# A change to a kernel

A Trainium2 kernel in Tile for eight cores. Each change is traced through the code before it is run; then its result is given, and at the end why.

## The inputs

From the reference program:

~~~python
D_MODEL = 1024
BATCH = 1
SEQ = 2048
DEPTH = 1
N_MEM = 256
GLA_HEADS = 4
GLA_DK = D_MODEL // 16
GLA_DV = D_MODEL // 8
GLA_RANK = 16
GLA_GATE_NORM = 16.0
GLA_CHUNK = 64
SB_HEADS = 4
SB_DH = D_MODEL // 16
SB_BLOCK = 128
SB_GROUPS = 8
MEM_HEADS = 4
MEM_DH = D_MODEL // 16
GLA_QK_W = GLA_HEADS * GLA_DK
GLA_V_W = GLA_HEADS * GLA_DV
SB_W = SB_HEADS * SB_DH
MEM_W = MEM_HEADS * MEM_DH
D_MIX = GLA_V_W + SB_W + MEM_W
SPLIT_NAMES = ("gla_q", "gla_k", "gla_v", "gla_gate", "gla_alpha",
               "sb_q", "sb_k", "sb_v", "sb_gate", "mem_q", "mem_gate")
SPLIT_SIZES = (GLA_QK_W, GLA_QK_W, GLA_V_W, GLA_V_W, GLA_RANK,
               SB_W, SB_W, SB_W, SB_W, MEM_W, MEM_W)
D_IN = 3088
ALPHA = (2.0 * DEPTH) ** 0.25
BETA = (8.0 * DEPTH) ** -0.25
LN_EPS = 1e-5
RMS_EPS = 1e-6
kernel_name = "gla_stickbreaking_memxattn_deepnorm_hybrid"
_drawn_inputs = setup_float32
def setup_float32(seed: int = 0) -> dict:
    key = jax.random.key(0)
    ks = jax.random.split(key, 10)
    x = jax.random.normal(ks[0], (BATCH, SEQ, D_MODEL), jnp.float32)
    mem = jax.random.normal(ks[1], (BATCH, N_MEM, D_MODEL), jnp.float32)
    col_scale = np.full((D_IN,), D_MODEL ** -0.5, np.float32)
    off = 0
    for name, n in zip(SPLIT_NAMES, SPLIT_SIZES):
        if name in ("gla_v", "sb_v"):
            col_scale[off:off + n] *= BETA
        off += n
    w_in = jax.random.normal(ks[2], (DEPTH, D_MODEL, D_IN), jnp.float32) * jnp.asarray(col_scale)
    w_alpha2 = jax.random.normal(ks[3], (DEPTH, GLA_RANK, GLA_QK_W), jnp.float32) * GLA_RANK ** -0.5
    b_alpha = 0.1 * jax.random.normal(ks[4], (DEPTH, GLA_QK_W), jnp.float32)
    gla_norm_w = 1.0 + 0.02 * jax.random.normal(ks[5], (DEPTH, GLA_DV), jnp.float32)
    mkv_scale = np.concatenate([np.full((MEM_W,), D_MODEL ** -0.5, np.float32),
                                np.full((MEM_W,), D_MODEL ** -0.5 * BETA, np.float32)])
    w_mem_kv = jax.random.normal(ks[6], (DEPTH, D_MODEL, 2 * MEM_W), jnp.float32) * jnp.asarray(mkv_scale)
    w_out = jax.random.normal(ks[7], (DEPTH, D_MIX, D_MODEL), jnp.float32) * (D_MIX ** -0.5 * BETA)
    ln_g = 1.0 + 0.02 * jax.random.normal(ks[8], (DEPTH, D_MODEL), jnp.float32)
    ln_b = 0.02 * jax.random.normal(ks[9], (DEPTH, D_MODEL), jnp.float32)
    return {"x": x, "mem": mem, "w_in": w_in, "w_alpha2": w_alpha2, "b_alpha": b_alpha,
            "gla_norm_w": gla_norm_w, "w_mem_kv": w_mem_kv, "w_out": w_out,
            "ln_g": ln_g, "ln_b": ln_b}
def setup_float32(seed=0):
    import zlib
    import numpy as np
    out = dict(_drawn_inputs(seed))
    spreads = {}
    factors = {'mem': 6.657,
     'b_alpha': 6.255,
     'gla_norm_w': 43.02,
     'w_mem_kv': 5.744,
     'ln_g': 8.984,
     'ln_b': 8.555}
    for name, (base, spread) in spreads.items():
        noise = np.random.default_rng([zlib.crc32(name.encode()), seed]).standard_normal(out[name].shape)
        drawn = base * np.exp(spread * noise) if base else spread * noise
        out[name] = __import__('jax').numpy.asarray(drawn.astype(out[name].dtype))
    for name, factor in factors.items():
        out[name] = (out[name] * factor).astype(out[name].dtype)
    return out
def setup_inputs():
    return {k: jnp.asarray(v).astype(jnp.bfloat16) for k, v in setup_float32(0).items()}
~~~

## The kernel

This version passes the check below.

~~~python
import numpy as np
import ml_dtypes
import concourse.bass as bass
import concourse.tile as tile
from concourse import mybir
from concourse.libnrt import PhysicalAddress, get_dma_mask_from_physical, logical_to_physical_core_id
BF = mybir.dt.bfloat16
F32 = mybir.dt.float32
AF = mybir.ActivationFunctionType
OP = mybir.AluOpType
AX = mybir.AxisListType
GROUPS = [list(range(8))]
ALPHA = 2.0 ** 0.25
LN_EPS = 1e-5
RMS_EPS = 1e-6
NARM = 512
ECLAMP = 2.35e17
def input_shard_spec():
    return {}
def _tables():
    bf = ml_dtypes.bfloat16
    k = np.arange(128)[:, None]
    j = np.arange(128)[None, :]
    ident = (k == j).astype(np.float32)
    incl = (k >= j).astype(np.float32)
    comp = (k < j).astype(np.float32)
    rms = np.full((128, 128), 1.0 / 128.0, np.float32)
    tri64 = ((k % 64) <= np.arange(64)[None, :]).astype(np.float32)
    cb = np.concatenate([ident, incl, comp, rms, tri64], axis=1).astype(bf)
    tri = (k < j).astype(np.float32)
    one = np.ones((128, 128), np.float32)
    zero = np.zeros((128, 128), np.float32)
    pm = np.stack([np.concatenate([zero, tri], 1), np.concatenate([tri, one], 1)]).astype(bf)
    cf = np.zeros((2, 128, 8), np.float32)
    cf[:, :64, 0] = 1.0 / 16.0
    cf[:, 64:, 0] = -1.0 / 16.0
    cf[:, :64, 1] = np.log(0.125)
    cf[:, 64:, 2] = 1.0
    cf[1, :, 3] = 1.0
    cf[:, :, 4] = RMS_EPS
    cf[:, :, 5] = LN_EPS
    return cb, pm, cf
def kernel(tc, ins, outs):
    nc = tc.nc
    POOL = mybir.EngineType.Pool
    out = outs[0]
    cb_np, pm_np, cf_np = _tables()
    cb_d = nc.inline_tensor(cb_np, name="cb_tab")
    pm_d = nc.inline_tensor(pm_np, name="pm_tab")
    cf_d = nc.inline_tensor(cf_np, name="cf_tab")
    pid = nc.partition_id()
    par = pid % 2
    hd = pid // 2
    x3 = ins["x"].rearrange("o (b s r) c -> (o s) r b c", s=2, r=128)
    w_in = ins["w_in"][0].rearrange("(kt p) c -> p kt c", p=128)
    with (
        tc.sbuf_pool(name="c", bufs=1) as cp,
        tc.sbuf_pool(name="wk", bufs=1) as wp,
        tc.psum_pool(name="ps", bufs=4) as pp,
        tc.psum_pool(name="psz", bufs=1) as pz,
        tc.psum_pool(name="psr", bufs=1) as pr,
    ):
        nc.scalar.preload_act_table_set("natural_log_exp_and_others")
        cb = cp.tile([128, 576], BF, name="cb")
        cf = cp.tile([128, 8], F32, name="cf")
        pm = cp.tile([128, 2, 128], BF, name="pm")
        xr = cp.tile([128, 8, 1024], BF, name="xr", tag="big")
        wT1 = cp.tile([128, 8, 128], BF, name="wT1")
        wT2 = cp.tile([128, 8, 128], BF, name="wT2")
        wT3 = cp.tile([128, 8, 128], BF, name="wT3")
        wT4 = cp.tile([128, 8, 128], BF, name="wT4")
        wT5 = cp.tile([128, 8, 128], BF, name="wT5")
        wR = cp.tile([128, 8, 192], BF, name="wR")
        wkv = cp.tile([128, 8, 128], BF, name="wkv")
        memr = cp.tile([128, 2, 1024], BF, name="memr")
        wout = cp.tile([128, 8, 1024], BF, name="wout")
        wa2 = cp.tile([128, 128], BF, name="wa2")
        nwb = cp.tile([128, 1], BF, name="nwb")
        lngb = cp.tile([128, 2, 1024], BF, name="lngb")
        xres = [cp.tile([128, 1024], BF, name=f"xres{g}") for g in range(2)]
        zt = cp.tile([128, 512], BF, name="zt")
        nc.vector.memset(zt[:], 0.0)
        zero128 = zt[:, 0:128]
        warm = pp.tile([128, 512], F32, name="warm", tag="ps")
        for i in range(14):
            nc.tensor.matmul(warm[:], zero128, zt[:], start=True, stop=True)
        nc.vector.memset(wT5[:, :, 64:128], 0.0)
        nc.vector.memset(wa2[:], 0.0)
        rmask_t = cp.tile([128, 8, 64], F32, name="rmask")
        nc.vector.memset(rmask_t[:], 1.0)
        nc.vector.memset(rmask_t[:, :, 0:1], 0.0)
        def wl(eng, dst, base, n):
            eng.dma_start(out=dst, in_=w_in[:, :, bass.ds(base + hd * n, n)])
        def xl(i):
            nc.sync.dma_start(
                out=xr[:, 2 * i:2 * i + 2, :],
                in_=x3[bass.ds(par, 1), :, 2 * i:2 * i + 2, :].rearrange("s r b c -> (s r) b c"),
            )
        nc.scalar.dma_start(out=cb[:], in_=cb_d[:])
        xl(0)
        wl(nc.scalar, wT1[:, :, 0:64], 1552, 64)
        wl(nc.scalar, wT1[:, :, 64:128], 1808, 64)
        xl(1)
        wl(nc.scalar, wR[:, :, 0:64], 2064, 64)
        wl(nc.sync, wR[:, :, 64:192], 512, 128)
        xl(2)
        xl(3)
        wl(nc.sync, wT5[:, :, 0:64], 2576, 64)
        nc.sync.dma_start(out=wT5[:, :, 64:80], in_=w_in[:, :, 1536:1552])
        nc.gpsimd.dma_start(out=pm[:], in_=pm_d[bass.ds(par, 1), :, :].rearrange("s p (a c) -> (s p) a c", a=2))
        nc.gpsimd.dma_start(out=cf[:], in_=cf_d[bass.ds(par, 1), :, :].rearrange("s p c -> (s p) c"))
        for e in range(2):
            nc.gpsimd.dma_start(
                out=wa2[64:80, e * 64:e * 64 + 64], in_=ins["w_alpha2"][0][:, bass.ds(hd * 64, 64)]
            )
            nc.gpsimd.dma_start(
                out=wa2[96:97, e * 64:e * 64 + 64], in_=ins["b_alpha"][0:1, bass.ds(hd * 64, 64)]
            )
        nc.gpsimd.dma_start(out=nwb[:], in_=ins["gla_norm_w"][0].rearrange("(p o) -> p o", o=1))
        def loads_b():
            wl(nc.sync, wT4[:, :, 0:64], 2320, 64)
            wl(nc.sync, wT4[:, :, 64:128], 2832, 64)
            nc.sync.dma_start(out=memr[:], in_=ins["mem"][0].rearrange("(t p) c -> p t c", p=128))
            wkv_v = ins["w_mem_kv"][0].rearrange("(kt p) c -> p kt c", p=128)
            for e in range(2):
                nc.sync.dma_start(
                    out=wkv[:, :, e * 64:e * 64 + 64], in_=wkv_v[:, :, bass.ds(e * 256 + hd * 64, 64)]
                )
            wl(nc.sync, wT3[:], 1024, 128)
            wl(nc.sync, wT2[:, :, 0:64], 0, 64)
            wl(nc.sync, wT2[:, :, 64:128], 256, 64)
        def loads_c():
            wo = ins["w_out"][0]
            wouv = wout[:].rearrange("p (h t) c -> p h t c", t=2)
            nc.sync.dma_start(out=wouv[0:64, :, 1, :], in_=wo[512:768, :].rearrange("(h p) c -> p h c", p=64))
            nc.sync.dma_start(out=wouv[64:128, :, 1, :], in_=wo[768:1024, :].rearrange("(h p) c -> p h c", p=64))
            nc.sync.dma_start(out=wouv[:, :, 0, :], in_=wo[0:512, :].rearrange("(h p) c -> p h c", p=128))
            for g in range(2):
                xg = ins["x"][0][g * 1024:g * 1024 + 1024, :].rearrange("(a s j e) c -> s e a j c", a=4, s=2, j=16,
                                                                        e=8)
                for e in range(2):
                    nc.sync.dma_start(out=xres[g][e * 64:e * 64 + 64, :],
                                      in_=xg[e, bass.ds(pid, 1), :, :, :].rearrange("e a j c -> (e a) j c"))
            nc.sync.dma_start(out=lngb[:, 0, :], in_=ins["ln_g"][0:1, :].broadcast_to([128, 1024]))
            nc.sync.dma_start(out=lngb[:, 1, :], in_=ins["ln_b"][0:1, :].broadcast_to([128, 1024]))
        ident = cb[:, 0:128]
        incl = cb[:, 128:256]
        comp = cb[:, 256:384]
        rmsm = cb[:, 384:512]
        tri64 = cb[:, 512:576]
        sgn = cf[:, 0:1]
        lnq = cf[:, 1:2]
        indk = cf[:, 2:3]
        sv = cf[:, 3:4]
        reps = cf[:, 4:5]
        leps = cf[:, 5:6]
        rmask = rmask_t[:].rearrange("p a b -> p (a b)")
        xT = [cp.tile([128, 8, 512], BF, name=f"xT{i}") for i in range(2)]
        qk = [cp.tile([128, 512], BF, name=f"qk{i}") for i in range(2)]
        vown = [cp.tile([128, 4, 128], BF, name=f"vown{i}") for i in range(2)]
        gv = [cp.tile([128, 4, 128], BF, name=f"gv{i}") for i in range(2)]
        kall = [cp.tile([128, 2, 512], BF, name=f"kall{i}") for i in range(2)]
        vall = [cp.tile([128, 2, 4, 128], BF, name=f"vall{i}") for i in range(2)]
        mqa = [cp.tile([128, 512], BF, name=f"mqa{i}") for i in range(2)]
        gg = [cp.tile([128, 512], BF, name=f"gg{i}") for i in range(2)]
        sg = [cp.tile([128, 512], BF, name=f"sg{i}") for i in range(2)]
        AT = [cp.tile([128, 4, 128], BF, name=f"AT{i}") for i in range(2)]
        kda = [cp.tile([128, 4, 128], BF, name=f"kda{i}") for i in range(2)]
        kdb = [cp.tile([128, 4, 128], BF, name=f"kdb{i}") for i in range(2)]
        ks = [cp.tile([128, 512], BF, name=f"ks{i}") for i in range(2)]
        qk1 = [cp.tile([128, 512], BF, name=f"qk1{i}") for i in range(2)]
        UDown = [cp.tile([64, 516], F32, name=f"UDown{i}") for i in range(2)]
        UDall = [cp.tile([64, 2, 516], F32, name=f"UDall{i}") for i in range(2)]
        Ua = [cp.tile([64, 4, 128], F32, name=f"Ua{i}") for i in range(2)]
        dch = [cp.tile([64, 4, 2], F32, name=f"dch{i}") for i in range(2)]
        Sp = [cp.tile([64, 5, 128], F32, name=f"Sp{i}") for i in range(2)]
        Sa = [cp.tile([128, 4, 128], BF, name=f"Sa{i}") for i in range(2)]
        Sb = [cp.tile([128, 4, 128], BF, name=f"Sb{i}") for i in range(2)]
        kmT = cp.tile([128, 256], BF, name="kmT")
        vm = cp.tile([128, 2, 128], BF, name="vm")
        memT = cp.tile([128, 8, 256], BF, name="memT")
        mix = [[cp.tile([128, 8, 64], BF, name=f"mix{i}_{t}") for t in range(2)] for i in range(2)]
        mrx = [[cp.tile([128, 512], BF, name=f"mrx{i}_{t}") for t in range(2)] for i in range(2)]
        fout = [cp.tile([128, 1024], BF, name=f"fout{i}") for i in range(2)]
        for i in range(2):
            eng = nc.vector if i == 0 else nc.gpsimd
            for t in (vown[i][:, :, 64:128], kall[i][64:128, :, :], AT[i][:], kda[i][:], kdb[i][:],
                      ks[i][64:128, :], Sa[i][64:128], Sb[i][64:128]):
                eng.memset(t, 0.0)
            nc.gpsimd.memset(mqa[i][96:128, :], 0.0)
            nc.gpsimd.memset(mqa[i][96:97, :], 1.0)
        nc.gpsimd.memset(kmT[64:128, :], 0.0)
        nc.gpsimd.memset(vm[:, :, 0:64], 0.0)
        nc.gpsimd.memset(Sp[0][:, 0, :], 0.0)
        def psb():
            return pp.tile([128, 512], F32, name="ps", tag="ps")
        def psb16(shape):
            return pp.tile(shape, BF, name="ps16", tag="ps")
        def target(arm, r):
            ph = logical_to_physical_core_id(arm.logical - arm.logical % 8 + r, arm.node_id_4)
            pa = PhysicalAddress.from_phys(ph, node_id=arm.node_id_4)
            return dict(pid=pa.pnc, routing_id=pa.rid, dma_engine_mask=get_dma_mask_from_physical(int(arm) % 128, ph))
        ecount = [0]
        def evac(out_ap, in_ap):
            ecount[0] += 1
            if ecount[0] % 2:
                nc.vector.tensor_copy(out_ap, in_ap)
            else:
                nc.scalar.copy(out_ap, in_ap)
        def x_transposes(hf):
            for b in range(4):
                ps = psb16([128, 8, 128])
                for kt in range(8):
                    nc.tensor.transpose(ps[:, kt, :], xr[:, hf * 4 + b, kt * 128:kt * 128 + 128], ident)
                evac(xT[hf][:, :, b * 128:b * 128 + 128], ps[:])
        def projT(w, hf):
            ps = psb()
            for kt in range(8):
                nc.tensor.matmul(ps[:], w[:, kt, :], xT[hf][:, kt, :], start=kt == 0, stop=kt == 7)
                if kt % 2 and kt < 7:
                    yield
            return ps
        def proj_qk(hf):
            ps = yield from projT(wT1, hf)
            nc.vector.tensor_copy(qk[hf][:], ps[:])
        def proj_v(hf):
            for b2 in range(2):
                ps = pp.tile([128, 2, 192], F32, name="psv", tag="ps")
                for b in range(2):
                    blk = b2 * 2 + b
                    for kt in range(8):
                        nc.tensor.matmul(ps[:, b, :], xT[hf][:, kt, blk * 128:blk * 128 + 128], wR[:, kt, :],
                                         start=kt == 0, stop=kt == 7)
                nc.vector.tensor_copy(vown[hf][:, b2 * 2:b2 * 2 + 2, 0:64], ps[:, :, 0:64])
                nc.scalar.copy(gv[hf][:, b2 * 2:b2 * 2 + 2, :], ps[:, :, 64:192])
        def pair_exchange(pairs, n):
            with tc.collective(replica_groups=GROUPS, shared_outs=[d[:] for d, _ in pairs], sems=1,
                               alternate_barrier_sems=True) as cc:
                (rv,) = cc.sems
                for arm in tc.SwitchCoreId([POOL], n=NARM):
                    r = arm.logical % 8
                    for dst in (r, r ^ 1):
                        t = target(arm, dst)
                        for dt, src in pairs:
                            np_ = src.shape[0]
                            d = dt[0:np_, r % 2]
                            cc.remote_dma(d, src, remote_sem=rv, **t)
                cc.wait_inc(rv, 16 * 2 * len(pairs), acquire=[d[:] for d, _ in pairs])
        def kv_exchange(hf):
            pair_exchange([(kall[hf], qk[hf][64:128, :]), (vall[hf], vown[hf][:])], 2)
        def proj_mqa(hf):
            ps = yield from projT(wT5, hf)
            nc.scalar.copy(mqa[hf][0:96, :], ps[0:96, :])
            yield
        def gate(w, hf, dst):
            ps = yield from projT(w, hf)
            t = wp.tile([128, 512], F32, name="gt")
            nc.scalar.activation(t[:], ps[:], AF.Exp, scale=-1.0)
            nc.vector.tensor_scalar_min(t[:], t[:], ECLAMP)
            nc.scalar.activation(t[:], t[:], AF.Ln, bias=1.0)
            nc.scalar.activation(t[:], t[:], AF.Exp, scale=-1.0)
            nc.vector.tensor_tensor(dst[hf][:], ps[:], t[:], op=OP.mult)
            yield
        def mixmul(hf, t, psl, src, gt):
            nc.vector.tensor_tensor(mix[hf][t][psl].rearrange("p S i -> p i S"),
                                    src[psl].rearrange("p (i S) -> p i S", S=8),
                                    gt[hf][psl].rearrange("p (i S) -> p i S", S=8), op=OP.mult)
        def mem_kv():
            for t in range(2):
                ps = psb16([128, 8, 128])
                for kt in range(8):
                    nc.tensor.transpose(ps[:, kt, :], memr[:, t, kt * 128:kt * 128 + 128], ident)
                evac(memT[:, :, t * 128:t * 128 + 128], ps[:])
                yield
            ps = pp.tile([128, 256], F32, name="pskm", tag="ps")
            for kt in range(8):
                nc.tensor.matmul(ps[:], wkv[:, kt, :], memT[:, kt, :], start=kt == 0, stop=kt == 7)
            nc.vector.tensor_copy(kmT[0:64, :], ps[0:64, :])
            yield
            ps = pp.tile([128, 2, 128], F32, name="psvm", tag="ps")
            for t in range(2):
                for kt in range(8):
                    nc.tensor.matmul(ps[:, t, :], memT[:, kt, t * 128:t * 128 + 128], wkv[:, kt, :],
                                     start=kt == 0, stop=kt == 7)
            nc.vector.tensor_copy(vm[:, :, 64:128], ps[:, :, 64:128])
            yield
        def mem_s(hf):
            pn = wp.tile([128, 4, 256], BF, name="pn")
            for b2 in range(2):
                ps = pp.tile([128, 2, 256], F32, name="pss", tag="ps")
                for b in range(2):
                    blk = b2 * 2 + b
                    nc.tensor.matmul(ps[:, b, :], mqa[hf][:, blk * 128:blk * 128 + 128], kmT[:], start=True, stop=True)
                mx = wp.tile([128, 2], F32, name="mx", bufs=2)
                nc.vector.tensor_reduce(mx[:], ps[:], axis=AX.X, op=OP.max)
                nmx = wp.tile([128, 2], F32, name="nmx", bufs=2)
                nc.vector.tensor_scalar_mul(nmx[:], mx[:], -0.125)
                sm = wp.tile([128, 2], F32, name="sm", bufs=2)
                pe = wp.tile([128, 2, 256], BF, name="pe")
                for b in range(2):
                    nc.scalar.activation(pe[:, b, :], ps[:, b, :], AF.Exp, bias=nmx[:, b:b + 1], scale=0.125,
                                         accum_out=sm[:, b:b + 1])
                rs = wp.tile([128, 2], F32, name="rs", bufs=2)
                nc.vector.reciprocal(rs[:], sm[:])
                for b in range(2):
                    nc.vector.tensor_scalar_mul(pn[:, b2 * 2 + b, :], pe[:, b, :], rs[:, b:b + 1])
            return pn
        def mem_t(hf, pn):
            pT = pp.tile([128, 2, 512], BF, name="pT", tag="ps")
            for b in range(4):
                for t in range(2):
                    nc.tensor.transpose(pT[:, t, b * 128:b * 128 + 128], pn[:, b, t * 128:t * 128 + 128], ident)
            pTs = wp.tile([128, 2, 512], BF, name="pTs")
            nc.vector.tensor_copy(pTs[:], pT[:])
            return pTs
        def mem_o(hf, pTs):
            po = psb()
            for t in range(2):
                nc.tensor.matmul(po[:], vm[:, t, :], pTs[:, t, :], start=t == 0, stop=t == 1)
            mixmul(hf, 1, slice(64, 128), po, sg)
        def gla_a(hf):
            pl = psb()
            nc.tensor.matmul(pl[:], wa2[:], mqa[hf][:], start=True, stop=True)
            ax = wp.tile([128, 512], F32, name="ax")
            nc.scalar.activation(ax[:], pl[:], AF.Abs)
            m0 = wp.tile([128, 512], F32, name="m0")
            nc.vector.tensor_scalar_min(m0[:], pl[:], 0.0)
            nc.scalar.activation(ax[:], ax[:], AF.Exp, scale=-1.0)
            nc.scalar.activation(ax[:], ax[:], AF.Ln, bias=1.0)
            nc.vector.tensor_tensor(m0[:], m0[:], ax[:], op=OP.subtract)
            G = wp.tile([128, 8, 64], F32, name="G")
            Gf = G[:].rearrange("p a b -> p (a b)")
            nc.vector.tensor_tensor_scan(Gf, rmask, m0[:], 0.0, op0=OP.mult, op1=OP.add)
            Tk = wp.tile([128, 8, 1], F32, name="Tk", bufs=2)
            nc.vector.tensor_scalar_mul(Tk[:], G[:, :, 63:64], indk)
            D1 = wp.tile([128, 8, 64], F32, name="D1")
            nc.gpsimd.tensor_tensor(D1[:], G[:], Tk[:].broadcast_to([128, 8, 64]), op=OP.subtract)
            D2 = wp.tile([128, 8, 64], F32, name="D2")
            nc.gpsimd.tensor_tensor(D2[:], G[:], G[:, :, 31:32].broadcast_to([128, 8, 64]), op=OP.subtract)
            nc.vector.tensor_scalar(D2[:], D2[:], -640.0, 640.0, op0=OP.max, op1=OP.min)
            nc.scalar.activation(D1[:], D1[:], AF.Exp, scale=sgn, bias=lnq)
            nc.scalar.activation(D2[:], D2[:], AF.Exp, scale=sgn, bias=lnq)
            nc.scalar.activation(dch[hf][:].rearrange("p b t -> p (b t)"), G[0:64, :, 63], AF.Exp, scale=1.0 / 16.0)
            return D1, D2
        def gla_b(hf, D1, D2):
            ps = yield from projT(wT2, hf)
            E1 = D1[:].rearrange("p a b -> p (a b)")
            E2 = D2[:].rearrange("p a b -> p (a b)")
            nc.vector.tensor_tensor(qk1[hf][:], ps[:], E1, op=OP.mult)
            q2 = wp.tile([128, 512], BF, name="q2")
            nc.vector.tensor_tensor(q2[:], ps[:], E2, op=OP.mult)
            nc.gpsimd.tensor_copy(ks[hf][0:64, :], q2[64:128, :])
            return q2
        def gla_c(hf, q2):
            pA = pp.tile([128, 4, 128], F32, name="pA", tag="ps")
            for b in range(4):
                sl = slice(b * 128, b * 128 + 128)
                nc.tensor.matmul(pA[:, b, :], ks[hf][:, sl], q2[:, sl], start=True, stop=True)
            for e in range(2):
                pr_ = slice(e * 64, e * 64 + 64)
                nc.vector.tensor_tensor(
                    AT[hf][pr_, :, e * 64:e * 64 + 64], pA[pr_, :, e * 64:e * 64 + 64],
                    tri64[pr_, :].unsqueeze(1).broadcast_to([64, 4, 64]), op=OP.mult)
            pk = psb16([128, 4, 128])
            for b in range(4):
                nc.tensor.transpose(pk[:, b, :], qk1[hf][:, b * 128:b * 128 + 128], ident)
            nc.vector.tensor_copy(kda[hf][0:64, :, 0:64], pk[0:64, :, 64:128])
            nc.vector.tensor_copy(kdb[hf][64:128, :, 0:64], pk[64:128, :, 64:128])
        def gla_d(hf):
            pU = pp.tile([128, 4, 128], F32, name="pU", tag="ps")
            for b in range(4):
                nc.tensor.matmul(pU[:, b, :], kda[hf][:, b, :], gv[hf][:, b, :], start=True, stop=True)
            nc.vector.tensor_copy(Ua[hf][:], pU[0:64])
            pV = pp.tile([128, 4, 128], F32, name="pV", tag="ps")
            for b in range(4):
                nc.tensor.matmul(pV[:, b, :], kdb[hf][:, b, :], gv[hf][:, b, :], start=True, stop=True)
            U = UDown[hf][:, 0:512].rearrange("p (b v) -> p b v", b=4)
            t = wp.tile([64, 4, 128], F32, name="ut")
            nc.gpsimd.tensor_tensor(t[:], Ua[hf][:], dch[hf][:, :, 1:2].broadcast_to([64, 4, 128]), op=OP.mult)
            nc.vector.tensor_tensor(U, t[:], pV[0:64], op=OP.add)
            nc.vector.tensor_tensor(UDown[hf][:, 512:516], dch[hf][:, :, 0], dch[hf][:, :, 1], op=OP.mult)
        def gla_state(hf):
            Ue = UDall[hf][:, 0, 0:512].rearrange("p (b v) -> p b v", b=4)
            Uo = UDall[hf][:, 1, 0:512].rearrange("p (b v) -> p b v", b=4)
            De = UDall[hf][:, 0, 512:516]
            Do = UDall[hf][:, 1, 512:516]
            Up = wp.tile([64, 4, 128], F32, name="Up")
            nc.gpsimd.tensor_tensor(Up[:], Ue, Do.unsqueeze(2).broadcast_to([64, 4, 128]), op=OP.mult)
            nc.gpsimd.tensor_tensor(Up[:], Up[:], Uo, op=OP.add)
            Dp = wp.tile([64, 4], F32, name="Dp", bufs=2)
            nc.gpsimd.tensor_tensor(Dp[:], De, Do, op=OP.mult)
            c1 = wp.tile([64, 4], F32, name="c1", bufs=2)
            nc.gpsimd.tensor_scalar(c1[:], De, 1.0, sv[0:64, :], op0=OP.subtract, op1=OP.mult)
            nc.gpsimd.tensor_scalar_add(c1[:], c1[:], 1.0)
            for p in range(4):
                last = Sp[1][:, 0, :] if (hf == 0 and p == 3) else Sp[hf][:, p + 1, :]
                nc.vector.scalar_tensor_tensor(last, Sp[hf][:, p, :], Dp[:, p:p + 1], Up[:, p, :],
                                               op0=OP.mult, op1=OP.add)
            t = wp.tile([64, 4, 128], F32, name="st")
            nc.gpsimd.tensor_tensor(t[:], Sp[hf][:, 0:4, :], c1[:].unsqueeze(2).broadcast_to([64, 4, 128]), op=OP.mult)
            so = wp.tile([64, 4, 128], F32, name="so")
            nc.vector.scalar_tensor_tensor(so[:], Ue, sv[0:64, :], t[:], op0=OP.mult, op1=OP.add)
            nc.gpsimd.tensor_copy(Sa[hf][0:64], so[:])
            t2 = wp.tile([64, 4, 128], F32, name="st2")
            nc.gpsimd.tensor_tensor(t2[:], so[:], dch[hf][:, :, 0:1].broadcast_to([64, 4, 128]), op=OP.mult)
            nc.gpsimd.tensor_tensor(Sb[hf][0:64], t2[:], Ua[hf][:], op=OP.add)
        def gla_out(hf):
            po = pp.tile([128, 512], F32, name="po", tag="ps")
            for b in range(4):
                sl = slice(b * 128, b * 128 + 128)
                nc.tensor.matmul(po[:, sl], gv[hf][:, b, :], AT[hf][:, b, :], start=True, stop=False, skip_group_check=True)
                for e, S in ((0, Sa), (1, Sb)):
                    s2 = slice(b * 128 + e * 64, b * 128 + e * 64 + 64)
                    nc.tensor.matmul(po[:, s2], S[hf][:, b, :], qk1[hf][:, s2], start=False, stop=e == 1,
                                     skip_group_check=True)
            sq = wp.tile([128, 512], BF, name="sq")
            nc.scalar.activation(sq[:], po[:], AF.Square)
            pq = psb()
            nc.tensor.matmul(pq[:], rmsm, sq[:], start=True, stop=True)
            rn = wp.tile([128, 512], F32, name="rn")
            nc.scalar.activation(rn[:], pq[:], AF.Ln, bias=reps)
            nc.scalar.activation(rn[:], rn[:], AF.Exp, scale=-0.5)
            on = wp.tile([128, 512], BF, name="on")
            nc.vector.scalar_tensor_tensor(on[:], po[:], nw32[:], rn[:], op0=OP.mult, op1=OP.mult)
            mixmul(hf, 0, slice(0, 128), on, gg)
        def sb_all():
            seq = [(g, p) for g in range(2) for p in range(4 * g + 3, -1, -1)]
            def zstep(g, p):
                kh, kb = p // 4, p % 4
                c0 = max(0, p - 4 * g) * 128
                ksl = slice(kb * 128, kb * 128 + 128)
                z = pz.tile([128, 2, 512], F32, name="z", tag="z")
                for e in range(2):
                    nc.tensor.matmul(z[:, e, c0:512], kall[kh][:, 1 - e, ksl], qk[g][:, c0:512], start=True, stop=True)
                ee = wp.tile([128, 2, 512], BF, name="ee", bufs=3)
                nc.scalar.activation(ee[:, :, c0:512], z[:, :, c0:512], AF.Exp, scale=0.125)
                nc.vector.tensor_scalar_min(ee[:, :, c0:512], ee[:, :, c0:512], ECLAMP)
                if p >= 4 * g:
                    nc.vector.tensor_tensor(ee[:, :, c0:c0 + 128], ee[:, :, c0:c0 + 128], pm[:], op=OP.mult)
                return ee
            def lnstep(g, p, ee):
                c0 = max(0, p - 4 * g) * 128
                sp = wp.tile([128, 2, 512], BF, name="sp", bufs=2)
                nc.scalar.activation(sp[:, :, c0:512], ee[:, :, c0:512], AF.Ln, bias=1.0)
                return sp
            ee = zstep(*seq[0])
            sp = lnstep(*seq[0], ee)
            yield
            for i, (g, p) in enumerate(seq):
                kh, kb = p // 4, p % 4
                c0 = max(0, p - 4 * g) * 128
                if p == 4 * g + 3:
                    run = pr.tile([128, 512], F32, name="run", tag="run")
                    nc.tensor.matmul(run[:], zero128, zt[:], start=True, stop=False, skip_group_check=True)
                    oacc = pr.tile([128, 512], F32, name="oacc", tag="oacc")
                    nc.tensor.matmul(oacc[:], zero128, zt[:], start=True, stop=False, skip_group_check=True)
                ww = wp.tile([128, 2, 512], BF, name="ww", bufs=2)
                def inc(e):
                    nc.tensor.matmul(run[:, c0:512], incl, sp[:, e, c0:512], start=False, stop=False,
                                     skip_group_check=True)
                    nc.scalar.activation(ww[:, e, c0:512], run[:, c0:512], AF.Exp, scale=-1.0)
                def cmp(e):
                    nc.tensor.matmul(run[:, c0:512], comp, sp[:, e, c0:512], start=False, stop=False,
                                     skip_group_check=True)
                def wmul(e):
                    nc.vector.tensor_tensor(ww[:, e, c0:512], ww[:, e, c0:512], ee[:, e, c0:512], op=OP.mult)
                def pv(e):
                    nc.tensor.matmul(oacc[:, c0:512], vall[kh][:, 1 - e, kb, :], ww[:, e, c0:512], start=False,
                                     stop=(p == 0 and e == 1), skip_group_check=True)
                inc(0)
                if i + 1 < len(seq):
                    ee2 = zstep(*seq[i + 1])
                wmul(0)
                yield
                cmp(0)
                inc(1)
                if i + 1 < len(seq):
                    sp2 = lnstep(*seq[i + 1], ee2)
                wmul(1)
                yield
                if p > 0:
                    cmp(1)
                pv(0)
                pv(1)
                if p == 0:
                    mixmul(g, 1, slice(0, 64), oacc, sg)
                    yield "done"
                else:
                    yield
                if i + 1 < len(seq):
                    ee, sp = ee2, sp2
        def mix_a2a(g, t):
            with tc.collective(replica_groups=GROUPS, shared_outs=[mrx[g][t][:]], sems=1) as cc:
                (rv,) = cc.sems
                n = cc.remote_dma_broadcast_einops(mrx[g][t][:], mix[g][t][:], remote_sem=rv,
                                                   rearrange="R p S i -> S p (R i)")
                cc.wait_inc(rv, n, acquire=[mrx[g][t][:]])
        def out_proj_t(g, t, pss, last):
            if pss is None:
                pss = [psb(), psb()]
            for n in range(2):
                for h in range(4):
                    nc.tensor.matmul(pss[n][:], mrx[g][t][:, h * 128:h * 128 + 128], wout[:, h * 2 + t, n * 512:n * 512 + 512],
                                     start=(last == 0 and h == 0), stop=(last == 1 and h == 3), skip_group_check=True)
                    if h % 2:
                        yield
            return pss
        def out_ln(g, pss):
            y = wp.tile([128, 1024], F32, name="y")
            st = wp.tile([128, 2, 6], F32, name="st6", bufs=2)
            for n in range(2):
                nsl = slice(n * 512, n * 512 + 512)
                nc.vector.scalar_tensor_tensor(y[:, nsl], xres[g][:, nsl], ALPHA, pss[n][:], op0=OP.mult, op1=OP.add)
                nc.vector.bn_stats(st[:, n, :], y[:, nsl])
            ag = wp.tile([128, 2], F32, name="ag", bufs=2)
            nc.vector.bn_aggr(ag[:], st[:].rearrange("p a b -> p (a b)"))
            rst = wp.tile([128, 1], F32, name="rst", bufs=2)
            nc.scalar.activation(rst[:], ag[:, 1:2], AF.Ln, bias=leps)
            nc.scalar.activation(rst[:], rst[:], AF.Exp, scale=-0.5)
            yn = wp.tile([128, 1024], BF, name="yn")
            for n in range(2):
                nsl = slice(n * 512, n * 512 + 512)
                nc.vector.tensor_scalar(yn[:, nsl], y[:, nsl], ag[:, 0:1], rst[:], op0=OP.subtract, op1=OP.mult)
                nc.vector.tensor_tensor(yn[:, nsl], yn[:, nsl], lngb[:, 0, nsl], op=OP.mult)
                nc.vector.tensor_tensor(fout[g][:, nsl], yn[:, nsl], lngb[:, 1, nsl], op=OP.add)
        def out_gather(g):
            fin = cp.tile([128, 8, 1024], BF, name="fin", tag="big")
            for e in range(2):
                psl = slice(e * 64, e * 64 + 64)
                with tc.collective(replica_groups=GROUPS, shared_outs=[fin[psl]], sems=1) as cc:
                    (rv,) = cc.sems
                    k = cc.remote_dma_broadcast_einops(fin[psl], fout[g][psl, :], remote_sem=rv,
                                                       repeat="R P F -> S P R F")
                    cc.wait_inc(rv, k, acquire=[fin[psl]])
                ov = out[0][g * 1024:g * 1024 + 1024, :].rearrange("(a s j e) c -> s a j (e c)", a=4, s=2, j=16)
                for q in range(2):
                    eng = nc.sync if q == 0 else nc.scalar
                    eng.dma_start(out=ov[e, 2 * q:2 * q + 2],
                                  in_=fin[e * 64 + q * 32:e * 64 + q * 32 + 32].rearrange("p r c -> p (r c)"))
        def run_all(gen):
            for _ in gen:
                pass
        nw32 = cp.tile([128, 1], F32, name="nw32")
        def fill():
            yield from gate(wT4, 0, sg)
            D1, D2 = gla_a(0)
            yield
            yield from mem_kv()
            yield from proj_mqa(1)
            q2 = yield from gla_b(0, D1, D2)
            yield from gate(wT3, 0, gg)
            pn = mem_s(0)
            yield
            gla_c(0, q2)
            yield
            D1, D2 = gla_a(1)
            yield from gate(wT4, 1, sg)
            gla_d(0)
            pair_exchange([(UDall[0], UDown[0][:])], 1)
            yield
            pTs = mem_t(0, pn)
            yield
            yield from gate(wT3, 1, gg)
            mem_o(0, pTs)
            yield
            q2 = yield from gla_b(1, D1, D2)
            pn = mem_s(1)
            yield
            gla_c(1, q2)
            yield
            nc.vector.tensor_copy(nw32[:], nwb[:])
            gla_state(0)
            pTs = mem_t(1, pn)
            yield
            gla_d(1)
            pair_exchange([(UDall[1], UDown[1][:])], 1)
            yield
            mem_o(1, pTs)
            yield
            mix_a2a(0, 1)
            gla_out(0)
            mix_a2a(0, 0)
            yield
            gla_state(1)
            pss0 = yield from out_proj_t(0, 1, None, 0)
            yield from out_proj_t(0, 0, pss0, 1)
            out_ln(0, pss0)
            out_gather(0)
            gla_out(1)
            yield
            mix_a2a(1, 0)
        with tc.manual_schedule(engines={mybir.EngineType.PE, mybir.EngineType.Pool, mybir.EngineType.SP}):
            x_transposes(0)
            run_all(proj_qk(0))
            proj_v(0)
            kv_exchange(0)
            nc.vector.tensor_copy(wT4[0:1, 0, 0:1], vown[0][0:1, 3, 0:1])
            loads_b()
            x_transposes(1)
            run_all(proj_mqa(0))
            run_all(proj_qk(1))
            proj_v(1)
            kv_exchange(1)
            nc.vector.tensor_copy(wout[0:1, 1, 0:1], kall[1][0:1, 0, 0:1])
            loads_c()
        F = fill()
        for _ in sb_all():
            for _ in range(2):
                next(F, None)
        run_all(F)
        pss1 = [psb(), psb()]
        run_all(out_proj_t(1, 0, pss1, 0))
        mix_a2a(1, 1)
        run_all(out_proj_t(1, 1, pss1, 1))
        out_ln(1, pss1)
        out_gather(1)
~~~

## The check

Each version is built for the chip and then run in the instruction-level simulator with its race detector on. The run must end, and the outputs must be finite and agree with the reference within bounds. A version can fail by a data race, a semaphore race, a deadlock, NaN or inf, wrong values, a read of memory that it has not written, or a refusal by the build. The simulator fills memory that was never written with NaN and refuses most reads of bytes that still belong to an earlier tile. Tile gives a tile its slot at its first write; tiles of one tag take their slots in the order in which the code first writes them, while other ready work may be reordered; a deadlock over slots is found when the kernel is built. The race detector takes semaphore waits and drains, with what follows from them, as order. Queue order serves between TensorE's matmuls and transposes, except in the row-tile case below; on another engine it does not order a compute instruction's write after an earlier compute instruction's read, whatever the distance. It also counts as data races, when nothing orders them, two engines on one PSUM bank and 32-partition quadrant, reads included; two matmuls from different row tiles of one tiling mode into one bank and quadrant; and two Pool instructions in which different Q7 cores both read or both write the same 16 partitions, the cores being counted from each operand's start partition. A wait on an engine's compute instruction covers its earlier compute instructions. Most reads of SBUF or PSUM bytes last written under another tensor's name are refused, padding included.

## Change 1, to the kernel above

~~~diff
--- before.py
+++ after.py
@@ -71,8 +71,8 @@
         wT4 = cp.tile([128, 8, 128], BF, name="wT4")
         wT5 = cp.tile([128, 8, 128], BF, name="wT5")
         wR = cp.tile([128, 8, 192], BF, name="wR")
-        wkv = cp.tile([128, 8, 128], BF, name="wkv")
-        memr = cp.tile([128, 2, 1024], BF, name="memr")
+        wkv = cp.tile([128, 8, 128], BF, name="wkv", tag="w0")
+        memr = cp.tile([128, 2, 1024], BF, name="memr", tag="m0")
         wout = cp.tile([128, 8, 1024], BF, name="wout")
         wa2 = cp.tile([128, 128], BF, name="wa2")
         nwb = cp.tile([128, 1], BF, name="nwb")
@@ -155,7 +155,8 @@
         reps = cf[:, 4:5]
         leps = cf[:, 5:6]
         rmask = rmask_t[:].rearrange("p a b -> p (a b)")
-        xT = [cp.tile([128, 8, 512], BF, name=f"xT{i}") for i in range(2)]
+        xTt = cp.tile([128, 2, 8, 512], BF, name="xT", tag="bigT")
+        xT = [xTt[:, i] for i in range(2)]
         qk = [cp.tile([128, 512], BF, name=f"qk{i}") for i in range(2)]
         vown = [cp.tile([128, 4, 128], BF, name=f"vown{i}") for i in range(2)]
         gv = [cp.tile([128, 4, 128], BF, name=f"gv{i}") for i in range(2)]
@@ -178,7 +179,7 @@
         Sb = [cp.tile([128, 4, 128], BF, name=f"Sb{i}") for i in range(2)]
         kmT = cp.tile([128, 256], BF, name="kmT")
         vm = cp.tile([128, 2, 128], BF, name="vm")
-        memT = cp.tile([128, 8, 256], BF, name="memT")
+        memT = cp.tile([128, 8, 256], BF, name="memT", tag="m1")
         mix = [[cp.tile([128, 8, 64], BF, name=f"mix{i}_{t}") for t in range(2)] for i in range(2)]
         mrx = [[cp.tile([128, 512], BF, name=f"mrx{i}_{t}") for t in range(2)] for i in range(2)]
         fout = [cp.tile([128, 1024], BF, name=f"fout{i}") for i in range(2)]
@@ -314,28 +315,26 @@
             nc.vector.tensor_copy(pTs[:], pT[:])
             return pTs
         def mem_o(hf, pTs):
-            po = psb()
             for t in range(2):
-                nc.tensor.matmul(po[:], vm[:, t, :], pTs[:, t, :], start=t == 0, stop=t == 1)
-            mixmul(hf, 1, slice(64, 128), po, sg)
+                nc.tensor.matmul(oaccs[hf][:], vm[:, t, :], pTs[:, t, :], start=False, stop=False,
+                                 skip_group_check=True)
         def gla_a(hf):
             pl = psb()
             nc.tensor.matmul(pl[:], wa2[:], mqa[hf][:], start=True, stop=True)
             ax = wp.tile([128, 512], F32, name="ax")
             nc.scalar.activation(ax[:], pl[:], AF.Abs)
             m0 = wp.tile([128, 512], F32, name="m0")
-            nc.vector.tensor_scalar_min(m0[:], pl[:], 0.0)
             nc.scalar.activation(ax[:], ax[:], AF.Exp, scale=-1.0)
             nc.scalar.activation(ax[:], ax[:], AF.Ln, bias=1.0)
-            nc.vector.tensor_tensor(m0[:], m0[:], ax[:], op=OP.subtract)
+            nc.vector.scalar_tensor_tensor(m0[:], pl[:], 0.0, ax[:], op0=OP.min, op1=OP.subtract)
             G = wp.tile([128, 8, 64], F32, name="G")
             Gf = G[:].rearrange("p a b -> p (a b)")
             nc.vector.tensor_tensor_scan(Gf, rmask, m0[:], 0.0, op0=OP.mult, op1=OP.add)
             Tk = wp.tile([128, 8, 1], F32, name="Tk", bufs=2)
             nc.vector.tensor_scalar_mul(Tk[:], G[:, :, 63:64], indk)
-            D1 = wp.tile([128, 8, 64], F32, name="D1")
+            D1 = wp.tile([128, 8, 64], F32, name="D1", bufs=2)
             nc.gpsimd.tensor_tensor(D1[:], G[:], Tk[:].broadcast_to([128, 8, 64]), op=OP.subtract)
-            D2 = wp.tile([128, 8, 64], F32, name="D2")
+            D2 = wp.tile([128, 8, 64], F32, name="D2", bufs=2)
             nc.gpsimd.tensor_tensor(D2[:], G[:], G[:, :, 31:32].broadcast_to([128, 8, 64]), op=OP.subtract)
             nc.vector.tensor_scalar(D2[:], D2[:], -640.0, 640.0, op0=OP.max, op1=OP.min)
             nc.scalar.activation(D1[:], D1[:], AF.Exp, scale=sgn, bias=lnq)
@@ -349,7 +348,7 @@
             nc.vector.tensor_tensor(qk1[hf][:], ps[:], E1, op=OP.mult)
             q2 = wp.tile([128, 512], BF, name="q2")
             nc.vector.tensor_tensor(q2[:], ps[:], E2, op=OP.mult)
-            nc.gpsimd.tensor_copy(ks[hf][0:64, :], q2[64:128, :])
+            nc.scalar.copy(ks[hf][0:64, :], q2[64:128, :])
             return q2
         def gla_c(hf, q2):
             pA = pp.tile([128, 4, 128], F32, name="pA", tag="ps")
@@ -370,7 +369,7 @@
             pU = pp.tile([128, 4, 128], F32, name="pU", tag="ps")
             for b in range(4):
                 nc.tensor.matmul(pU[:, b, :], kda[hf][:, b, :], gv[hf][:, b, :], start=True, stop=True)
-            nc.vector.tensor_copy(Ua[hf][:], pU[0:64])
+            nc.scalar.copy(Ua[hf][:], pU[0:64])
             pV = pp.tile([128, 4, 128], F32, name="pV", tag="ps")
             for b in range(4):
                 nc.tensor.matmul(pV[:, b, :], kdb[hf][:, b, :], gv[hf][:, b, :], start=True, stop=True)
@@ -408,7 +407,10 @@
             po = pp.tile([128, 512], F32, name="po", tag="ps")
             for b in range(4):
                 sl = slice(b * 128, b * 128 + 128)
-                nc.tensor.matmul(po[:, sl], gv[hf][:, b, :], AT[hf][:, b, :], start=True, stop=False, skip_group_check=True)
+                m = nc.tensor.matmul(po[:, sl], gv[hf][:, b, :], AT[hf][:, b, :], start=True, stop=False,
+                                     skip_group_check=True)
+                if b == 0:
+                    after_sb(m)
                 for e, S in ((0, Sa), (1, Sb)):
                     s2 = slice(b * 128 + e * 64, b * 128 + e * 64 + 64)
                     nc.tensor.matmul(po[:, s2], S[hf][:, b, :], qk1[hf][:, s2], start=False, stop=e == 1,
@@ -423,6 +425,12 @@
             on = wp.tile([128, 512], BF, name="on")
             nc.vector.scalar_tensor_tensor(on[:], po[:], nw32[:], rn[:], op0=OP.mult, op1=OP.mult)
             mixmul(hf, 0, slice(0, 128), on, gg)
+        oaccs = []
+        last = [None]
+        def after_sb(inst):
+            if last[0] is not None:
+                tc.add_manual_dep(inst.ins, last[0].ins.name, mybir.DependencyInfo(
+                    mybir.DependencyClass.Sync, mybir.DependencyReason.DATA), reason="order")
         def sb_all():
             seq = [(g, p) for g in range(2) for p in range(4 * g + 3, -1, -1)]
             def zstep(g, p):
@@ -434,9 +442,13 @@
                     nc.tensor.matmul(z[:, e, c0:512], kall[kh][:, 1 - e, ksl], qk[g][:, c0:512], start=True, stop=True)
                 ee = wp.tile([128, 2, 512], BF, name="ee", bufs=3)
                 nc.scalar.activation(ee[:, :, c0:512], z[:, :, c0:512], AF.Exp, scale=0.125)
-                nc.vector.tensor_scalar_min(ee[:, :, c0:512], ee[:, :, c0:512], ECLAMP)
+                c1 = c0
                 if p >= 4 * g:
-                    nc.vector.tensor_tensor(ee[:, :, c0:c0 + 128], ee[:, :, c0:c0 + 128], pm[:], op=OP.mult)
+                    c1 = c0 + 128
+                    nc.vector.scalar_tensor_tensor(ee[:, :, c0:c1], ee[:, :, c0:c1], ECLAMP, pm[:],
+                                                   op0=OP.min, op1=OP.mult)
+                if c1 < 512:
+                    nc.vector.tensor_scalar_min(ee[:, :, c1:512], ee[:, :, c1:512], ECLAMP)
                 return ee
             def lnstep(g, p, ee):
                 c0 = max(0, p - 4 * g) * 128
@@ -453,6 +465,7 @@
                     run = pr.tile([128, 512], F32, name="run", tag="run")
                     nc.tensor.matmul(run[:], zero128, zt[:], start=True, stop=False, skip_group_check=True)
                     oacc = pr.tile([128, 512], F32, name="oacc", tag="oacc")
+                    oaccs.append(oacc)
                     nc.tensor.matmul(oacc[:], zero128, zt[:], start=True, stop=False, skip_group_check=True)
                 ww = wp.tile([128, 2, 512], BF, name="ww", bufs=2)
                 def inc(e):
@@ -465,7 +478,7 @@
                 def wmul(e):
                     nc.vector.tensor_tensor(ww[:, e, c0:512], ww[:, e, c0:512], ee[:, e, c0:512], op=OP.mult)
                 def pv(e):
-                    nc.tensor.matmul(oacc[:, c0:512], vall[kh][:, 1 - e, kb, :], ww[:, e, c0:512], start=False,
+                    last[0] = nc.tensor.matmul(oacc[:, c0:512], vall[kh][:, 1 - e, kb, :], ww[:, e, c0:512], start=False,
                                      stop=(p == 0 and e == 1), skip_group_check=True)
                 inc(0)
                 if i + 1 < len(seq):
@@ -483,7 +496,7 @@
                 pv(0)
                 pv(1)
                 if p == 0:
-                    mixmul(g, 1, slice(0, 64), oacc, sg)
+                    mixmul(g, 1, slice(0, 128), oacc, sg)
                     yield "done"
                 else:
                     yield
@@ -506,7 +519,7 @@
                         yield
             return pss
         def out_ln(g, pss):
-            y = wp.tile([128, 1024], F32, name="y")
+            y = cp.tile([128, 1024], F32, name=f"y{g}", tag=f"m{g}")
             st = wp.tile([128, 2, 6], F32, name="st6", bufs=2)
             for n in range(2):
                 nsl = slice(n * 512, n * 512 + 512)
@@ -517,78 +530,82 @@
             rst = wp.tile([128, 1], F32, name="rst", bufs=2)
             nc.scalar.activation(rst[:], ag[:, 1:2], AF.Ln, bias=leps)
             nc.scalar.activation(rst[:], rst[:], AF.Exp, scale=-0.5)
-            yn = wp.tile([128, 1024], BF, name="yn")
+            yn = cp.tile([128, 1024], BF, name=f"yn{g}", tag="w0")
             for n in range(2):
                 nsl = slice(n * 512, n * 512 + 512)
                 nc.vector.tensor_scalar(yn[:, nsl], y[:, nsl], ag[:, 0:1], rst[:], op0=OP.subtract, op1=OP.mult)
                 nc.vector.tensor_tensor(yn[:, nsl], yn[:, nsl], lngb[:, 0, nsl], op=OP.mult)
                 nc.vector.tensor_tensor(fout[g][:, nsl], yn[:, nsl], lngb[:, 1, nsl], op=OP.add)
-        def out_gather(g):
-            fin = cp.tile([128, 8, 1024], BF, name="fin", tag="big")
-            for e in range(2):
-                psl = slice(e * 64, e * 64 + 64)
-                with tc.collective(replica_groups=GROUPS, shared_outs=[fin[psl]], sems=1) as cc:
-                    (rv,) = cc.sems
-                    k = cc.remote_dma_broadcast_einops(fin[psl], fout[g][psl, :], remote_sem=rv,
-                                                       repeat="R P F -> S P R F")
-                    cc.wait_inc(rv, k, acquire=[fin[psl]])
-                ov = out[0][g * 1024:g * 1024 + 1024, :].rearrange("(a s j e) c -> s a j (e c)", a=4, s=2, j=16)
-                for q in range(2):
-                    eng = nc.sync if q == 0 else nc.scalar
-                    eng.dma_start(out=ov[e, 2 * q:2 * q + 2],
-                                  in_=fin[e * 64 + q * 32:e * 64 + q * 32 + 32].rearrange("p r c -> p (r c)"))
+        def gather_sends(cc, sems, fin, g):
+            for arm in tc.SwitchCoreId([POOL], n=NARM):
+                r = arm.logical % 8
+                t = target(arm, 0)
+                for q in range(4):
+                    cc.remote_dma(fin[q * 32:q * 32 + 32, r, :], fout[g][q * 32:q * 32 + 32, :],
+                                  remote_sem=sems[q], **t)
+        def gather_waits(cc, sems, fin):
+            for arm in tc.SwitchCoreId([POOL], n=NARM):
+                if arm.logical % 8 == 0:
+                    base = arm.logical - arm.logical % 8
+                    for q in range(4):
+                        n = 0
+                        for r in range(8):
+                            me = logical_to_physical_core_id(base + r, arm.node_id_4)
+                            n += bin(get_dma_mask_from_physical(me, int(arm) % 128)).count("1")
+                        cc.wait_inc(sems[q], n, acquire=[fin[q * 32:q * 32 + 32]])
+        def out_write(g, fin):
+            ov = out[0][g * 1024:g * 1024 + 1024, :].rearrange("(a s j e) c -> s a j (e c)", a=4, s=2, j=16)
+            for q in range(4):
+                eng = nc.sync if q % 2 == 0 else nc.scalar
+                eng.dma_start(out=ov[q // 2, 2 * (q % 2):2 * (q % 2) + 2],
+                              in_=fin[q * 32:q * 32 + 32].rearrange("p r c -> p (r c)"))
         def run_all(gen):
             for _ in gen:
                 pass
         nw32 = cp.tile([128, 1], F32, name="nw32")
         def fill():
+            DA = gla_a(0)
             yield from gate(wT4, 0, sg)
-            D1, D2 = gla_a(0)
-            yield
             yield from mem_kv()
-            yield from proj_mqa(1)
-            q2 = yield from gla_b(0, D1, D2)
+            DB = gla_a(1)
+            q2 = yield from gla_b(0, *DA)
+            pn0 = mem_s(0)
+            yield
             yield from gate(wT3, 0, gg)
-            pn = mem_s(0)
-            yield
             gla_c(0, q2)
-            yield
-            D1, D2 = gla_a(1)
-            yield from gate(wT4, 1, sg)
             gla_d(0)
             pair_exchange([(UDall[0], UDown[0][:])], 1)
             yield
-            pTs = mem_t(0, pn)
-            yield
-            yield from gate(wT3, 1, gg)
+            pTs = mem_t(0, pn0)
+            yield
+            q2 = yield from gla_b(1, *DB)
             mem_o(0, pTs)
             yield
-            q2 = yield from gla_b(1, D1, D2)
-            pn = mem_s(1)
-            yield
+            pn1 = mem_s(1)
+            yield
+            yield from gate(wT4, 1, sg)
             gla_c(1, q2)
+            gla_d(1)
+            pair_exchange([(UDall[1], UDown[1][:])], 1)
             yield
             nc.vector.tensor_copy(nw32[:], nwb[:])
             gla_state(0)
-            pTs = mem_t(1, pn)
-            yield
-            gla_d(1)
-            pair_exchange([(UDall[1], UDown[1][:])], 1)
-            yield
-            mem_o(1, pTs)
-            yield
             mix_a2a(0, 1)
             gla_out(0)
             mix_a2a(0, 0)
             yield
+            pTs = mem_t(1, pn1)
+            yield
+            mem_o(1, pTs)
+            yield
+            yield from gate(wT3, 1, gg)
             gla_state(1)
-            pss0 = yield from out_proj_t(0, 1, None, 0)
+            gla_out(1)
+            pss0 = [psb(), psb()]
+            yield from out_proj_t(0, 1, pss0, 0)
             yield from out_proj_t(0, 0, pss0, 1)
             out_ln(0, pss0)
-            out_gather(0)
-            gla_out(1)
-            yield
-            mix_a2a(1, 0)
+            yield
         with tc.manual_schedule(engines={mybir.EngineType.PE, mybir.EngineType.Pool, mybir.EngineType.SP}):
             x_transposes(0)
             run_all(proj_qk(0))
@@ -600,6 +617,7 @@
             run_all(proj_mqa(0))
             run_all(proj_qk(1))
             proj_v(1)
+            run_all(proj_mqa(1))
             kv_exchange(1)
             nc.vector.tensor_copy(wout[0:1, 1, 0:1], kall[1][0:1, 0, 0:1])
             loads_c()
@@ -608,9 +626,22 @@
             for _ in range(2):
                 next(F, None)
         run_all(F)
+        fin0 = cp.tile([128, 8, 1024], BF, name="fin0", tag="big")
+        fin1 = cp.tile([128, 8, 1024], BF, name="fin1", tag="bigT")
+        with tc.collective(replica_groups=GROUPS, shared_outs=[mrx[1][0][:], mrx[1][1][:], fin0[:]], sems=6) as cc:
+            for t in range(2):
+                if t == 1:
+                    gather_sends(cc, cc.sems[2:], fin0, 0)
+                n = cc.remote_dma_broadcast_einops(mrx[1][t][:], mix[1][t][:], remote_sem=cc.sems[t],
+                                                   rearrange="R p S i -> S p (R i)")
+                cc.wait_inc(cc.sems[t], n, acquire=[mrx[1][t][:]])
+            gather_waits(cc, cc.sems[2:], fin0)
+        out_write(0, fin0)
         pss1 = [psb(), psb()]
         run_all(out_proj_t(1, 0, pss1, 0))
-        mix_a2a(1, 1)
         run_all(out_proj_t(1, 1, pss1, 1))
         out_ln(1, pss1)
-        out_gather(1)
+        with tc.collective(replica_groups=GROUPS, shared_outs=[fin1[:]], sems=4, alternate_barrier_sems=True) as cc:
+            gather_sends(cc, cc.sems, fin1, 1)
+            gather_waits(cc, cc.sems, fin1)
+        out_write(1, fin1)
~~~

### Trace

1. The hunks, in order.
- `wkv`, `memr` and `memT` get tags `w0`, `m0`, `m1`. The two `xT` tiles become one `[128, 2, 8, 512]` tile tagged `bigT`.
- `mem_o` accumulates into `oaccs[hf]` instead of its own bank.
- `gla_a` fuses min and subtract, and `D1`/`D2` get `bufs=2`.
- Two copies move to ScalarE: `ks` and `Ua`.
- `gla_out` gains a manual edge to `last[0]`.
- `zstep` fuses clamp and mask.
- `mixmul` on `oacc` covers partitions 0:128.
- `y` and `yn` move to tags `m0`/`m1` and `w0`.
- `out_gather` becomes `gather_sends`, `gather_waits` and `out_write`.
- `fill` is reordered, and `proj_mqa(1)` moves earlier.
- The tail uses one collective with six semaphores and one with four.

2. Tags. `memr` is 2*1024*2 = 4096 bytes and `y0` is 1024*4 = 4096. `memT` is 8*256*2 = 4096 and `y1` is 4096. `wkv` and `yn` are 2048 each. `xTt` is 16384 and so is `fin1`; `xr` and `fin0` likewise. `D1` and `D2` grow by 4096 together, while `y` and `yn` give back 6144, so space shrinks. Each earlier occupant has its last reader traced before the new tile: `memr` and `memT` in `mem_kv`, `xT` in `gate(wT3, 1, gg)`. Closed.

3. Is `oaccs[0]` complete before it is read? `gate` yields 4 times, `mem_kv` 4, `gla_b` 3. Counting `next(F)`: gate 1-4, `mem_kv` 5-8, `gla_b(0)` 9-11, `mem_s(0)` 12, gate 13-16, `gla_c`/`gla_d` 17, `mem_t(0)` 18, `gla_b(1)` 19-21, `mem_o(0)` 22. `sb_all` yields once, then three times a step. The read at step 3 (p=0) comes after 12 yields, which is 24 calls. Since 22 is below 24, `mem_o(0)` is traced first.

4. For the second half, `oaccs[1]` is appended at i=4, after 13 yields and 26 calls. `mem_s(1)` is call 23, the gate 24-27, `gla_c(1)`/`gla_d(1)` 28, `gla_out(0)` 29, `mem_t(1)` 30, `mem_o(1)` 31. `mem_o(1)` therefore finds the tile, and the last read is far later (37 yields, 74 calls, while `fill` ends at call 44). `mix_a2a(0, 1)` at call 29 follows the mixmul at 24. `sg[0]` is ready at call 4 and `sg[1]` at 27. Closed.

5. Does the accumulation add rightly? The zero matmul with `start=True` covers all 512 columns, so the written bits are set, and later matmuls add. By the Trainium skill's PSUM page a matmul without `first_mm` adds where the bit is set. `vm[:, :, 0:64]` is zero and `vown[:, :, 64:128]` is zero, so the halves do not mix. Closed.

6. Slots and the manual edge. At call 29 `last[0]` is the `pv(1)` of step 3; at call 36 (after 18 yields) it is that of step 4. Both are earlier in code order. Step 4 needs the `oacc` slot, freed by the mixmul that depends on `mem_o(0)`, itself earlier than `gla_out(0)`. `pss0` holds two of four `ps` slots until `out_ln(0)`, and nothing before that needs more. No cycle is found.

7. Scratch tiles. `DA` and `DB` are both live between `gla_a(1)` and `gla_b(0)`, and `bufs=2` holds them. `pn` is read by `mem_t(0)` at 18 before `mem_s(1)` at 23 writes it. `q2` is read at 17 before it is rewritten at 19-21. `pTs` is read at 22 before 30. `mqa[1]` is written in the manual block before `gla_a(1)`. Closed.

8. Operands. `scalar_tensor_tensor(m0, pl, 0.0, ax)` has one PSUM input. The masked `ee` slice is `[128, 2, 128]`, as is `pm`; min comes before mult, so an infinite exponential is clamped before it meets a zero mask. At p = 4g+3, c0 = 384 and c1 = 512, so the second clamp is skipped; at p = 4g, c1 = 128 and 128:512 is clamped. ScalarE may read the PSUM tile `pU`, and its copy of `q2[64:128]` to `ks[0:64]` has only one tensor input. Closed.

9. Semaphores of the tail. `sems[0]` and `sems[1]` serve the two broadcasts, `sems[2:]` the four quarters. Each of eight senders sends one DMA per quarter to core 0. `pair_exchange` waits for 16 per DMA; here `n` sums the bits of the sender-to-receiver mask. The two agree if the pair masks have sixteen bits and each enabled engine adds one. The mask function is left out. The arguments are (sender, receiver) in both `target` and `gather_waits`, so they match. The final collective alternates its barrier semaphores; barrier internals are not printed.

10. Who writes `fin0` on each core? The send is `t = target(arm, 0)`, executed by every arm r = 0..7. Core 0 receives r = 0..7 in all four 32-partition quarters, so its tile is full. Core 1 receives nothing, core 4 nothing, core 7 nothing. The removed `out_gather` used `repeat="R P F -> S P R F"`, which filled `fin` on every receiver.

11. Who reads `fin0`? `out_write(0, fin0)` stands outside any switch on the core id, so all eight cores execute `eng.dma_start(... in_=fin[q * 32:q * 32 + 32]...)`. Could `gather_waits` hold cores 1-7 back? `if arm.logical % 8 == 0:` emits waits only in the core-0 arms; the other arms are empty and fall through. The read therefore takes place on core 1 with no write to its `fin0` at all.

12. What lies in those bytes on core 1? `fin0` has tag `big`, a single slot that `xr` filled through `xl(0)` to `xl(3)`, and no later write touches it there. The read finds bytes last written under `xr`, which the check refuses. `fin1` on cores 1-7 likewise holds `xTt` bytes in slot `bigT`. Could `shared_outs=[... fin0[:]]` count as a write? It declares the destination, and no printed line shows it storing bytes. Whether only core 0's output is compared does not matter to a refusal of the read itself.

13. Remaining: `y1` in `m1` and `yn1` in `w0` are written before being read, each half before its own read. `fout[g]` is written whole before the sends.

14. Weighing. Scheduling, accumulation and slot lifetimes close. One fault is met on every schedule: cores 1-7 send rows out of `fin0`, which only core 0 receives, and the bytes still belong to `xr`. The doubt is whether the collective's declaration transfers those bytes or the other cores are left out of the check; the printed lines support neither. The forecast is a refused read of another tile's data, at the first `out_write`.

Verdict before the run: it reads memory that it has not written, or goes out of bounds (chance of passing: 37 in 100).

### Result

The version read memory that it had not written, or went out of bounds.

~~~text
concourse.bass_interp.WorkerFailure: Worker process crashed during simulation: 2 (exit code 1), 4 (exit code 1), 5 (exit code 1), 6 (exit code 1), 8 (exit code 1)
Worker 2 raised RuntimeError: Attempt to read data for sbuf tensor fin0_7327 (id: 184) accessed memory that's potentially conflicting with
- xr_120 (line 67, id: 9)
(The other workers' errors are in this exception's `raised`, and on stderr.)
~~~

## Trying a fix

Steps 10 to 12 found it: the message's `fin0_7327` over `xr_120` is slot `big` read on a core that `target(arm, 0)` never serves. Every core runs `out_write`, so every core needs all rows; quarter broadcasts supply them, for `fin1` over `xTt` too, without guessing which outputs count.

~~~diff
--- before.py
+++ after.py
@@ -538,20 +538,9 @@
                 nc.vector.tensor_tensor(fout[g][:, nsl], yn[:, nsl], lngb[:, 1, nsl], op=OP.add)
         def gather_sends(cc, sems, fin, g):
-            for arm in tc.SwitchCoreId([POOL], n=NARM):
-                r = arm.logical % 8
-                t = target(arm, 0)
-                for q in range(4):
-                    cc.remote_dma(fin[q * 32:q * 32 + 32, r, :], fout[g][q * 32:q * 32 + 32, :],
-                                  remote_sem=sems[q], **t)
-        def gather_waits(cc, sems, fin):
-            for arm in tc.SwitchCoreId([POOL], n=NARM):
-                if arm.logical % 8 == 0:
-                    base = arm.logical - arm.logical % 8
-                    for q in range(4):
-                        n = 0
-                        for r in range(8):
-                            me = logical_to_physical_core_id(base + r, arm.node_id_4)
-                            n += bin(get_dma_mask_from_physical(me, int(arm) % 128)).count("1")
-                        cc.wait_inc(sems[q], n, acquire=[fin[q * 32:q * 32 + 32]])
+            for q in range(4):
+                psl = slice(q * 32, q * 32 + 32)
+                k = cc.remote_dma_broadcast_einops(fin[psl], fout[g][psl, :], remote_sem=sems[q],
+                                                   repeat="R P F -> S P R F")
+                cc.wait_inc(sems[q], k, acquire=[fin[psl]])
         def out_write(g, fin):
             ov = out[0][g * 1024:g * 1024 + 1024, :].rearrange("(a s j e) c -> s a j (e c)", a=4, s=2, j=16)
@@ -636,5 +625,4 @@
                                                    rearrange="R p S i -> S p (R i)")
                 cc.wait_inc(cc.sems[t], n, acquire=[mrx[1][t][:]])
-            gather_waits(cc, cc.sems[2:], fin0)
         out_write(0, fin0)
         pss1 = [psb(), psb()]
@@ -644,4 +632,3 @@
         with tc.collective(replica_groups=GROUPS, shared_outs=[fin1[:]], sems=4, alternate_barrier_sems=True) as cc:
             gather_sends(cc, cc.sems, fin1, 1)
-            gather_waits(cc, cc.sems, fin1)
         out_write(1, fin1)
~~~

All eight cores receive eight rows in each of four quarters, and each `out_write` quarter waits for its own count, so no `xr` or `xTt` byte is read. The joined collectives, quarter semaphores and separate slots stay. The new risk is the helper on 32 partitions, where the first kernel used 64, and six broadcasts under one entry barrier. A numerical or semaphore fault that the crash hid is also possible, so passing is likely but not sure. Chance of passing: 66 in 100.

The patched version passed the check.

The run confirms that filling `fin0` and `fin1` on every core removes the refused reads, and that broadcasts of 32 partitions pass; it was not run on a chip. The fault is cured. The patch gives up sending to core 0 alone. "so every core needs all rows" is too strong: if only core 0's output counts, guarding both `out_write` calls by core would do, but no run tested that.

## Why change 1 failed

The rule that decides comes from the check's text: most reads of SBUF or PSUM bytes last written under another tensor's name are refused. It holds on each core separately. Before the change, `remote_dma_broadcast_einops(fin[psl], ...)` wrote every receiver's buffer, so a store that ran on all the cores had its own tile's data to read.

On a chip, cores 1 to 7 would store stale `xr` bytes in their own output, with no fault raised by that read; core 0's rows still arrive. By the code, likely only the checker objects (not run).

The trace in hindsight. Steps 10 to 12 decided it, by the real cause.

Step 4 is false: "37 yields, 74 calls". Before the last mixmul there are 1 + 11*3 + 2 = 36 yields, 72 calls; still above 44.

Step 7 is false: `q2` "rewritten at 19-21". Those are the three `projT` yields; the write is traced in call 22, still after the read at 17.

Step 11 is false in "emits waits only in the core-0 arms": `wait_inc` executes nothing, and at the join the other arms are padded up to the largest count. The count does not give those cores data of their own.

The result settles step 12's doubt: `shared_outs` does not take the bytes over. The second fault named there, `fin1`, is covered by the broadcasts in the patched version. Step 9 rested on an unprinted mask function, which the patched gathers no longer call for their counts.

To carry over. When a broadcast to all cores is replaced by sends to one core, check whether the code that reads the receive buffer still runs on every core, and who wrote those bytes under that name on each of them.
